# A change to a kernel

A Trainium2 kernel in raw Bass. Each change is traced through the code before it is run; then its result is given, and at the end why.

## The inputs

From the reference program:

~~~python
D_MODEL = 1024
BATCH = 1
SEQ = 512
DEPTH = 1
GRID_W = 64
CTX_LEN = 256
N_HEADS = 8
QK_NOPE_DIM = 128
ROPE_DIM = 64
V_HEAD_DIM = 128
QK_HEAD_DIM = QK_NOPE_DIM + ROPE_DIM
Q_LORA_RANK = 256
KV_LORA_RANK = 128
ROPE_BASE = 10000.0
ATTN_SCALE = QK_HEAD_DIM ** -0.5
Q_BLOCK = 128
POOL_WINDOWS = (2, 4, 8, 16)
POOL_GROUPS = 4
POOL_WIDTH = D_MODEL
POOL_GROUP_DIM = POOL_WIDTH // POOL_GROUPS
N_BRANCHES = 2
KV_IN = KV_LORA_RANK + ROPE_DIM
Q_OFF = KV_IN
POOL_OFF = Q_OFF + Q_LORA_RANK
GATE_OFF = POOL_OFF + POOL_WIDTH
IN_WIDTH = GATE_OFF + N_BRANCHES * D_MODEL
PEER_HEADS = 8
N_KEYS = 128
N_EXPERTS = N_KEYS * N_KEYS
PEER_QDIM = 256
PEER_HALF = PEER_QDIM // 2
PEER_TOPK = 16
TOKEN_CHUNK = 128
EPS = 1e-6
kernel_name = "hybrid_mla_pool_peer_dit_block"
_drawn_inputs = setup_inputs
def setup_inputs(seed: int = 0) -> dict:
    key = jax.random.key(seed)
    ks = jax.random.split(key, 22)
    f32 = jnp.float32
    def nrm(k, shape, scale):
        return jax.random.normal(k, shape, f32) * scale
    def gain(k, shape):
        return 1.0 + 0.1 * jax.random.normal(k, shape, f32)
    return {
        "x": nrm(ks[0], (BATCH, SEQ, D_MODEL), 1.0),
        "c": nrm(ks[1], (BATCH, D_MODEL), 1.0),
        "ctx": nrm(ks[2], (BATCH, CTX_LEN, D_MODEL), 1.0),
        "c_ctx": nrm(ks[3], (D_MODEL,), 1.0),
        "w_ada": nrm(ks[4], (DEPTH, D_MODEL, 6 * D_MODEL), 0.5 * D_MODEL ** -0.5),
        "b_ada": nrm(ks[5], (DEPTH, 6 * D_MODEL), 0.01),
        "g_mix_pre": gain(ks[6], (DEPTH, D_MODEL)),
        "g_mix_post": gain(ks[7], (DEPTH, D_MODEL)),
        "g_ffn_pre": gain(ks[8], (DEPTH, D_MODEL)),
        "g_ffn_post": gain(ks[9], (DEPTH, D_MODEL)),
        "w_in": nrm(ks[10], (DEPTH, D_MODEL, IN_WIDTH), D_MODEL ** -0.5),
        "g_q_lora": gain(ks[11], (DEPTH, Q_LORA_RANK)),
        "w_uq": nrm(ks[12], (DEPTH, Q_LORA_RANK, N_HEADS * QK_HEAD_DIM), Q_LORA_RANK ** -0.5),
        "g_kv_lora": gain(ks[13], (DEPTH, KV_LORA_RANK)),
        "w_ukv": nrm(ks[14], (DEPTH, KV_LORA_RANK, N_HEADS * (QK_NOPE_DIM + V_HEAD_DIM)), KV_LORA_RANK ** -0.5),
        "w_pool": nrm(ks[15], (DEPTH, POOL_GROUPS, POOL_GROUP_DIM, POOL_GROUP_DIM), POOL_GROUP_DIM ** -0.5),
        "pool_scale": gain(ks[16], (DEPTH, POOL_WIDTH)),
        "w_out": nrm(ks[17], (DEPTH, D_MODEL, D_MODEL), D_MODEL ** -0.5),
        "peer_wq": nrm(ks[18], (DEPTH, D_MODEL, PEER_HEADS * PEER_QDIM), D_MODEL ** -0.5),
        "peer_keys": nrm(ks[19], (DEPTH, 2, N_KEYS, PEER_HALF), PEER_HALF ** -0.5),
        "peer_u": nrm(ks[20], (DEPTH, N_EXPERTS, D_MODEL), D_MODEL ** -0.5),
        "peer_v": nrm(ks[21], (DEPTH, N_EXPERTS, D_MODEL), D_MODEL ** -0.5),
    }
def setup_inputs(seed=0):
    import zlib
    import numpy as np
    out = dict(_drawn_inputs(seed))
    spreads = {}
    factors = {'g_q_lora': 3.154}
    for name, (base, spread) in spreads.items():
        noise = np.random.default_rng([zlib.crc32(name.encode()), seed]).standard_normal(out[name].shape)
        drawn = base * np.exp(spread * noise) if base else spread * noise
        out[name] = __import__('jax').numpy.asarray(drawn.astype(out[name].dtype))
    for name, factor in factors.items():
        out[name] = (out[name] * factor).astype(out[name].dtype)
    return out
~~~

## The kernel

This version passes the check below. Parts that the changes do not touch are left out, as marked.

~~~python
import concourse.bass as bass
from concourse import mybir
from contextlib import ExitStack
F32 = mybir.dt.float32
F32R = mybir.dt.float32r
U32 = mybir.dt.uint32
ALU = mybir.AluOpType
ACT = mybir.ActivationFunctionType
AX = mybir.AxisListType
P = 128
D = 1024
KC = D // P
T = 512
TT = T // P
C = 256
CT = C // P
KEYS = T + C
H = 8
KT = KEYS // P
# ... lines 20 to 23 left out
PH = 8
NK = 128
TOPK = 16
EPS = 1e-6
JT = 128
G_TOK = 8
G_BLK = 64
G_FIRST = 44
G_STEPS = G_BLK // G_TOK
G_PIECE = NK // G_STEPS
ADA_W = 256
ADA_PE = 2 * D // ADA_W
# ... lines 36 to 38 left out
R_WPOOL = 28
R_WOUT = R_WPOOL + 2
R_WQ = R_WOUT + KC
R_U = R_WQ + 2 * PH
# ... lines 43 to 54 left out
        self.eng, self.sem, self.n = eng, sem, 0
# ... lines 56 to 60 left out
    def link(self, ins):
        self.add(ins)
        self.sync()
def build(nc, a, out):
    ctx = ExitStack()
    with ctx:
        arena_bytes = nc.sbuf_bytes_remaining // 64 * 64
        ctx.enter_context(nc.sbuf_tensor("arena", [P, arena_bytes // 4], F32))
# ... lines 69 to 81 left out
        sb = Region(0)
        ident = sb("ident", [P, P])
        ones = sb("ones", [P, P])
# ... lines 85 to 89 left out
        modf = sb("modf", [P, 4 * KC])
        a_mix = sb("a_mix", [P, KC, 2])
        a_ffn = sb("a_ffn", [P, KC])
# ... lines 93 to 98 left out
        rs = sb("rs", [P, 8])
# ... lines 100 to 103 left out
        g_row = sb("g_row", [P, 2, D])
        x_sb = sb("x_sb", [P, TT, D])
# ... lines 106 to 108 left out
        ht_hi = sb("ht_hi", [P, KC, T], F32R)
        ht_lo = sb("ht_lo", [P, KC, T], F32R)
        S = sb.at
        over = Region(S - 2 * 4 * KC * T)
        ada_h = [over(f"ada_h{b}", [P, KC, ADA_W]) for b in range(4)]
        sb = Region(S)
# ... lines 115 to 124 left out
        diag = Region(sb.at)("diag", [P, 2, D])
# ... lines 126 to 141 left out
        gates = sb("gates", [P, 2 * KC, T])
        over = Region(sb.at - 4 * 2 * KC * T)
        xn = over("xn", [P, TT + CT, D])
        ctx_sb = over("ctx_sb", [P, CT, D])
# ... lines 146 to 148 left out
        sb = Region(S)
# ... lines 150 to 162 left out
        v_hi = sb("v_hi", [P, KT, P], F32R)
# ... lines 164 to 172 left out
        assert sb.at <= KV_AT, (sb.at, KV_AT)
        sb = Region(S)
# ... lines 175 to 181 stand in the diff
        q_lo = [sb(f"q_lo{b}", [P, T], F32R) for b in range(2)]
        keys_raw = sb("keys_raw", [P, 2, NK])
        keys_hi = sb("keys_hi", [P, 2, NK], F32R)
        keys_lo = sb("keys_lo", [P, 2, NK], F32R)
        sb = Region(S + 4 * TT * 2 * PH * NK + 4 * 4 * T + 3 * 4 * 2 * NK)
# ... lines 187 to 213 left out
        sb = Region(S)
# ... lines 215 to 219 left out
        sb = Region(KEEP_END)
# ... lines 221 to 223 left out
        sb = Region(S)
# ... lines 225 to 229 left out
        ps = ctx.enter_context(nc.psum_tensor("ps", [P, 8, 512], F32))
        def bank(n, w=512):
            return ps[:, n, 0:w]
        def banks2(n, w):
            return ps[:, n:n + 2, :].rearrange("p a b -> p (a b)")[:, 0:w]
        def col(name, n=0):
            at = COL_AT[name] + n
            return cols[:, at:at + 1]
        gh_d = nc.dram_tensor("gelu_scratch", [JT, P, T], F32).ap()
        g_d = nc.dram_tensor("gate_scratch", [T // G_BLK, P, NK, G_BLK], F32).ap()
        def sem(name):
            return ctx.enter_context(nc.semaphore(name))
        cond_in, crow_in, const_in, x_in, keys_in = map(sem, ("cond_in", "crow_in", "const_in", "x_in", "keys_in"))
        ring_in = [sem(f"ring_in{b}") for b in range(2)]
        ring_hi, ring_lo, ring_used = sem("ring_hi"), sem("ring_lo"), sem("ring_used")
# ... lines 245 to 257 left out
        pooled_ready, pooled_hi, pooled_lo, pmix_used = map(
            sem, ("pooled_ready", "pooled_hi", "pooled_lo", "pmix_used"))
        diag_ready, rows_done, rows_ready = sem("diag_ready"), sem("rows_done"), sem("rows_ready")
        wqk_in, wv_in, wqk_hi_s, wqk_lo_s, wv_hi_s, wv_lo_s = map(
            sem, ("wqk_in", "wv_in", "wqk_hi_s", "wqk_lo_s", "wv_hi_s", "wv_lo_s"))
        pj_done, pj_hi, pj_free = sem("pj_done"), sem("pj_hi"), sem("pj_free")
        qr_rotated = sem("qr_rotated")
        s_done, max_ready, exp_ready, prob_ready = map(sem, ("s_done", "max_ready", "exp_ready", "prob_ready"))
        pt_turned, pt_hi_s, pt_lo_s = sem("pt_turned"), sem("pt_hi_s"), sem("pt_lo_s")
# ... lines 267 to 273 stand in the diff
        gh_stored = [sem(f"gh_stored{b}") for b in range(2)]
        g_stored = [sem(f"g_stored{b}") for b in range(2)]
        logits_ready, exp_all, sel_ready, sel_turned = map(sem, ("logits_ready", "exp_all", "sel_ready", "sel_turned"))
        kt_ready, eqj_ready, oh_ready, oh_lo_ready, g_built, g_lo_ready, g_copied = map(
            sem, ("kt_ready", "eqj_ready", "oh_ready", "oh_lo_ready", "g_built", "g_lo_ready", "g_copied"))
        def g_parts():
# ... lines 280 to 286 stand in the diff
                                       ("wq", R_WQ, 2 * PH), ("u", R_U, JT), ("v", R_V, JT)):
                if first <= t0 and t0 + n <= first + count:
                    return a[name], t0 - first
            raise AssertionError(t0)
        @block.sync
        def _(sp):
# ... lines 293 to 296 left out
            def ring_at(t):
                src, off = ring_src(t, 1)
                ring(t, off, src, t % 2, first=t < 2)
            def ada_row_load(c, b):
                if isinstance(c, int) and c < 2:
                    sp.wait_ge(mod_done, c + 1)
                else:
# ... lines 304 to 313 stand in the diff
                for b in range(2):
                    ring(2 * i + 2 + b, 2 * i + 2 + b, a["w_in"], b)
            ring_at(R_GATES)
            ring_at(R_GATES + 1)
            with sp.Fori(0, 7) as i:
# ... lines 319 to 346 left out
            def u_step(half, b):
                j = 2 * half + b
                ring(R_U + 2 + j, j + 2, a["u"], b)
                store_gelu(j, b)
# ... lines 351 to 353 left out
            def g_store(blk, piece, bb):
                sp.wait_ge(g_copied, (blk + 1) * G_STEPS)
                ns = bass.ds(G_PIECE * piece, G_PIECE)
                sp.dma_start(g_d[bass.ds(blk, 1), :, ns, :].rearrange("o p n t -> (o p) n t"),
                             g_blk[bb][:, ns, :]).then_inc(g_stored[bb], 16)
            with sp.Fori(0, T // G_BLK // 2) as q:
                for bb in range(2):
                    with sp.Fori(0, G_STEPS // 2) as i:
# ... lines 362 to 368 stand in the diff
                sp.wait_ge(g_stored[b], 16 * T // G_BLK // 2 * G_STEPS)
                sp.wait_ge(gh_stored[b], 16 * 2)
# ... lines 371 to 378 stand in the diff
            store_gelu(JT - 1, 1)
            for b in range(2):
                sp.wait_ge(gh_stored[b], 16 * JT // 2)
            with sp.Fori(0, JT // 4 - 1) as i:
                for q in range(2):
# ... lines 384 to 386 left out
                    sp.wait_ge(a_ready, 4 * i + 2 * q + 2)
                    pair_load(2 * i + q + 2, q)
# ... lines 389 to 395 stand in the diff
        def _(pool):
            def lo(t, b):
                pool.wait_ge(ring_hi, t + 1)
                nc.gpsimd.tensor_tensor(w_lo[b][:, :], w_raw[b][:, :], w_hi[b][:, :].bitcast(F32),
                                        ALU.subtract).then_inc(ring_lo, 1)
            def head_lo(h):
                pool.wait_ge(wqk_hi_s, h + 1)
                nc.gpsimd.tensor_tensor(wqk_lo[:, :], wqk_raw[:, :], wqk_hi[:, :].bitcast(F32),
                                        ALU.subtract).then_inc(wqk_lo_s, 1)
                pool.wait_ge(wv_hi_s, h + 1)
# ... lines 406 to 411 stand in the diff
                nc.gpsimd.tensor_tensor(hc_lo[:, k, :], ctmp[k % 2][:, :], hc_hi[:, k, :].bitcast(F32),
# ... lines 413 to 427 stand in the diff
                pool.wait_ge(eqj_ready, u + 1)
                nc.gpsimd.tensor_tensor(oh_j[b][:, :, 1, :], eq_j[b][:, :, :],
                                        kt_glo[:, bass.ds(G_TOK * u, G_TOK)].unsqueeze(2).to_broadcast([P, G_TOK, NK]),
                                        ALU.mult).then_inc(oh_lo_ready, 1)
            onehot_lo(0, 0)
            onehot_lo(1, 1)
            with pool.Fori(1, T // G_TOK // 2) as i:
                for b in range(2):
                    lo(R_U + G_FIRST + 2 * i + b, b)
                    onehot_lo(2 * i + b, b)
# ... lines 438 to 443 stand in the diff
            def hi(half, b, first=False):
                act.wait_ge(ring_in[b], 16 * half + 16)
                if not first:
# ... lines 447 to 454 stand in the diff
            act.dma_start(iota[:, :], a["iota"]).then_inc(const_in, 16)
# ... lines 456 to 460 left out
            for n in range(TT + CT):
                src = x_sb[:, n, :] if n < TT else ctx_sb[:, n - TT, :]
                step.add(nc.scalar.activation(xn[:, n, :], src, ACT.Square, accum_out=ss[:, n:n + 1]))
            step.sync()
            act.wait_ge(const_in, 96)
            nc.scalar.activation(std[:, 0:6], ss[:, 0:6], ACT.Sqrt, scale=1.0 / D, bias=col("eps")).then_inc(xstd_ready, 1)
# ... lines 467 to 477 stand in the diff
                    if s and k == 0:
                        act.wait_ge(ct_ready, KC)
                    nc.scalar.activation(dst[:, k, :], xn_t[:, k, t0:t0 + n], ACT.Identity,
                                         scale=a_mix[:, k, s:s + 1], bias=modc[:, k, s:s + 1]).then_inc(ht_hi_ready, 1)
            hi(1, 0)
# ... lines 483 to 516 left out
            nc.scalar.activation(cqn_hi[:, :, :], cq[:, :, :], ACT.Copy).then_inc(split_hi, 1)
            def gate_tile(half, b):
                n = 2 * half + b
                act.wait_ge(ring_used, R_GATES + n + 1)
# ... lines 521 to 529 stand in the diff
                    act.wait_ge(pj_done, before)
                nc.scalar.activation(wqk_hi[:, :], wqk_raw[:, :], ACT.Copy).then_inc(wqk_hi_s, 1)
            def wv_split(h):
                act.wait_ge(wv_in, 16 * h + 16)
                nc.scalar.activation(wv_hi[:, :], wv_raw[:, :], ACT.Copy).then_inc(wv_hi_s, 1)
            def pj(n, dst, src):
                act.wait_ge(pj_done, n + 1)
                nc.scalar.activation(dst, src, ACT.Copy).then_inc(pj_hi, 1)
            def prob_exp(s, qt, first=False):
# ... lines 539 to 541 left out
                nc.scalar.activation(prob[qt % 2][:, :], banks2(2 * (qt % 2), KEYS), ACT.Exp, scale=SCALE,
                                     bias=nmax[:, qt:qt + 1], accum_out=rsum[:, qt:qt + 1]).then_inc(exp_ready, 1)
            def pt_hi_copy(s, qt):
                act.wait_ge(pt_turned, s + 1)
                nc.scalar.activation(pt_hi[:, :, qt * P:(qt + 1) * P], banks2(4, KEYS).rearrange("p (k q) -> p k q", q=P),
# ... lines 547 to 553 stand in the diff
                act.wait_ge(qr_rotated, h + 1)
                nc.scalar.activation(qr_hi[:, :], qr_f[:, :], ACT.Copy).then_inc(pj_hi, 1)
            def k_part(n):
                pj(n + 2, k_hi[:, 0:T], bank(7))
            def k_ctx_part(n):
                pj(n + 3, k_hi[:, T:KEYS], bank(6, C))
            def mrg_hi_copy(h):
                act.wait_ge(mrg_ready, h + 1)
                nc.scalar.activation(ht_hi[:, bass.ds(h, 1), :].rearrange("p o t -> p (o t)"), mrg[:, :],
                                     ACT.Copy).then_inc(pj_hi, 1)
            def head(h, n, head0=False, last=False):
                s = 4 * h
                if not last:
# ... lines 567 to 580 stand in the diff
                if not last:
                    qk_part(h + 1, n + 3)
                    k_part(n + 3)
                pt_hi_copy(s + 3, 3)
                if not last:
# ... lines 586 to 602 stand in the diff
            head(H - 1, 7 * (H - 1) + 3, last=True)
            mrg_hi_copy(H - 1)
            for k in range(KC):
                hi(R_WOUT // 2 + 1 + k // 2, k % 2)
            def y_std(tt):
                if tt < TT - 1:
                    act.wait_ge(y_done, tt + 1)
                else:
                    act.wait_ge(ring_used, R_WQ)
                step.link(nc.scalar.activation(junk[:, :], banks2(2 * tt, D), ACT.Square, accum_out=ss[:, tt:tt + 1]))
# ... lines 613 to 619 stand in the diff
            y_std(0)
            for tt in range(1, TT):
                y_std(tt)
                xm_std(tt - 1)
# ... lines 624 to 630 stand in the diff
            nc.scalar.activation(keys_hi[:, :, :], keys_raw[:, :, :], ACT.Copy).then_inc(keys_hi_s, 1)
            def route(half, b, first=False):
                m = 2 * half + b
                act.wait_ge(ring_used, R_WQ + m + 1)
# ... lines 635 to 692 left out
        def _(dve):
            step = Steps(dve, dve_step)
# ... lines 695 to 697 left out
            for n in range(TT + CT):
                src = x_sb[:, n, :] if n < TT else ctx_sb[:, n - TT, :]
# ... lines 700 to 713 left out
            for k in range(KC):
# ... lines 715 to 717 left out
                v.tensor_scalar(htmp[k % 2][:, :], xn_t[:, k, 0:T], a_mix[:, k, 0:1], modc[:, k, 0:1],
                                ALU.mult, ALU.add).then_inc(htmp_ready, 1)
                v.tensor_scalar(ctmp[k % 2][:, :], xn_t[:, k, T:KEYS], a_mix[:, k, 1:2], modc[:, k, 1:2],
                                ALU.mult, ALU.add).then_inc(htmp_ready, 1)
                dve.wait_ge(htmp_ready, 2 * k + 1)
# ... lines 723 to 731 stand in the diff
            dve.wait_ge(kvq_copied, 3)
            v.tensor_tensor(sq[:, 0:KEYS], ckv[:, :], ckv[:, :], ALU.mult)
            v.tensor_tensor(sq[:, KEYS:KEYS + 2 * T], cq.rearrange("p a t -> p (a t)"), cq.rearrange("p a t -> p (a t)"),
                            ALU.mult).then_inc(sq_ready, 1)
# ... lines 736 to 788 left out
            for n, (m0, name) in enumerate(((0, "g_mix_post"), (3 * KC, "g_ffn_post"))):
                g = cols[:, COL_AT[name]:COL_AT[name] + KC]
                step.add(v.tensor_tensor(gcol[:, n, :], modf[:, m0:m0 + KC], g, ALU.mult))
            step.sync()
            for n in range(2):
# ... lines 794 to 803 stand in the diff
            rot_q = rot[:, 0:T]
            def row_max(s, qt, cnt):
                dve.wait_ge(s_done, s + 1)
                cnt.link(v.tensor_reduce(rowmax[:, qt:qt + 1], banks2(2 * (qt % 2), KEYS), AX.X, ALU.max))
                v.tensor_scalar(nmax[:, qt:qt + 1], rowmax[:, qt:qt + 1], -SCALE, None, ALU.mult).then_inc(max_ready, 1)
            def norm_rows(s, qt, cnt):
                dve.wait_ge(exp_ready, s + 1)
                cnt.link(v.reciprocal(rinv[:, qt:qt + 1], rsum[:, qt:qt + 1]))
                v.tensor_scalar(prob[qt % 2][:, :], prob[qt % 2][:, :], rinv[:, qt:qt + 1], None,
                                ALU.mult).then_inc(prob_ready, 1)
            def pt_lo_part(s, qt):
                dve.wait_ge(pt_hi_s, s + 1)
# ... lines 816 to 833 stand in the diff
                s = 4 * h
                row_max(s, 0, cnt)
                row_max(s + 1, 1, cnt)
# ... lines 837 to 851 stand in the diff
                    pj_lo(n + 5, k_lo[:, 0:T], bank(7), k_hi[:, 0:T])
# ... lines 853 to 865 stand in the diff
            with dve.Fori(1, H - 1) as h:
                cnt = Steps(dve, dve_step)
                cnt.n = h * PER_HEAD + (n0 - PER_HEAD)
# ... lines 869 to 881 stand in the diff
                v.tensor_scalar(xm_n[:, tt, :], x_sb[:, tt, :], rs2[:, tt:tt + 1], None, ALU.mult).then_inc(xmn_ready, 1)
            dve.wait_ge(rows_ready, 2)
            mid(0)
            for tt in range(1, TT):
                mid(tt)
                mid_norm(tt - 1)
# ... lines 888 to 895 stand in the diff
                dve.wait_ge(q_hi_s, m + 1)
                v.tensor_tensor(q_lo[b][:, :], bank(b), q_hi[b][:, :].bitcast(F32), ALU.subtract).then_inc(q_lo_s, 1)
            with dve.Fori(0, PH) as i:
# ... lines 899 to 1023 left out
            with dve.Fori(1, JT // 4) as i:
                for n in range(4):
                    weigh(4 * i + n, i, n % 2, n // 2)
# ... lines 1027 to 1034 stand in the diff
            mm = nc.tensor.matmul
            def mod(c):
                pe.wait_ge(ada_in[c], 16)
                for k in range(KC):
                    ins = mm(ps[0:2, c // 2, (c % 2) * ADA_W:(c % 2 + 1) * ADA_W], silu[:, k, :], ada_pe[c][:, k, :],
                             start=(k == 0), stop=(k == KC - 1))
                ins.then_inc(mod_done, 1)
# ... lines 1042 to 1051 stand in the diff
                return ins
            pe.wait_ge(silu_ready, 1)
# ... lines 1054 to 1057 left out
            for k in range(KC):
                for s, (t0, tn) in enumerate(((0, TT), (TT, CT))):
                    if k >= 2:
                        pe.wait_ge((xt_ready, ct_ready)[s], k - 1)
                    for n in range(tn):
                        ins = nc.tensor.transpose(ps[:, 4 + 2 * (k % 2) + s, n * P:(n + 1) * P],
# ... lines 1064 to 1068 left out
            for m in range(2 * KC):
                if m % 4 == 0:
                    pe.wait_ge(mod_copied, m // 4 + 1)
                ins = nc.tensor.transpose(ps[:, 4, 2 * m:2 * m + 2], mod_row[:, m * P:(m + 1) * P], ident[0:2, 0:2])
            ins.then_inc(mod_turned, 1)
            for t in range(2):
                ring_wait(t)
                for k in range(KC):
                    ks = slice(k * P, (k + 1) * P)
                    for dst, hi_t, lo_t, ready in ((bank(2 * t), ht_hi, ht_lo, ht_lo_ready),
# ... lines 1079 to 1081 left out
                        for q, (w, m) in enumerate(((w_hi[t], hi_t), (w_hi[t], lo_t), (w_lo[t], hi_t))):
                            ins = mm(dst, w[:, ks], m[:, k, :], start=(k == 0 and q == 0), stop=(k == KC - 1 and q == 2))
# ... lines 1084 to 1141 left out
            def values(h, k0, kn, dst):
                pe.wait_ge(wv_lo_s, h + 1)
                for k in range(k0, k0 + kn):
                    ks = slice(k * P, (k + 1) * P)
                    ins = three(dst[:, (k - k0) * P:(k - k0 + 1) * P],
# ... lines 1147 to 1155 left out
            def keys(h):
                wk = slice(4 * P, 5 * P)
                pe.wait_ge(qr_rotated, h + 1)
                three(bank(7), [(wqk_hi[:, wk], wqk_lo[:, wk], kvn_hi[:, 0:T], kvn_lo[:, 0:T])]).then_inc(pj_done, 1)
            def keys_ctx(n):
                wk = slice(4 * P, 5 * P)
                pe.wait_ge(pj_free, n)
                three(bank(6, C), [(wqk_hi[:, wk], wqk_lo[:, wk], kvn_hi[:, T:KEYS], kvn_lo[:, T:KEYS])]).then_inc(pj_done, 1)
            def head(h, n, head0=False, last=False):
# ... lines 1165 to 1180 left out
                if not last:
                    queries(h + 1, n)
                    keys(h + 1)
# ... lines 1184 to 1193 stand in the diff
                if m % 4 == 0:
                    ring_wait(t)
# ... lines 1196 to 1200 left out
                for k in range(2):
                    at = (g % 2) * 512 + k * 256 + half * P
                    for w, x in ((w_hi[b], ht_hi), (w_hi[b], ht_lo), (w_lo[b], ht_hi)):
                        ins = mm(bank(m % 6), w[:, at:at + P], x[:, 2 * g + k, :], start=(q == 0), stop=(q == 5))
# ... lines 1205 to 1221 stand in the diff
            head(H - 1, 7 * (H - 1) + 3, last=True)
            pe.wait_ge(pt_lo_s, 4 * H)
            three(bank(6), [(v_hi[:, k, :], v_lo[:, k, :], pt_hi[:, k, :], pt_lo[:, k, :])
                            for k in range(KT)]).then_inc(pj_done, 1)
            def rows(b, sh, sl, start, stop, done=None):
                for tt in range(TT):
                    ts = slice(tt * P, (tt + 1) * P)
                    for q, (s_, w_) in enumerate(((sh, w_hi[b]), (sh, w_lo[b]), (sl, w_hi[b]))):
                        for dh in range(2):
                            ins = mm(bank(2 * tt + dh), s_[:, ts], w_[:, dh * 512:(dh + 1) * 512],
# ... lines 1232 to 1235 left out
            pe.wait_ge(pj_free, 7 * H)
            for k in range(KC):
                t = R_WOUT + k
                ring_wait(t)
                last = k == KC - 1
# ... lines 1241 to 1257 stand in the diff
                    pe.wait_ge(sc_copied, m - 1)
                for tt in range(TT):
                    ts = slice(tt * P, (tt + 1) * P)
                    ins = three(ps[:, 2 + b, tt * P:(tt + 1) * P],
# ... lines 1262 to 1282 left out
            def gate_matrices(u, b, first=False):
# ... lines 1284 to 1287 left out
                for q in range(G_TOK):
                    ins = mm(ps[:, q // 2, (q % 2) * 2 * NK:(q % 2 + 1) * 2 * NK], oh_i[b][:, q, :],
# ... lines 1290 to 1405 left out
~~~

## The check

Each version is built for the chip and then run in the instruction-level simulator with its race detector on. The run must end, and the outputs must be finite and agree with the reference within bounds. A version can fail by a data race, a semaphore race, a deadlock, NaN or inf, wrong values, a read of memory that it has not written, or a refusal by the build. The simulator fills memory that was never written with NaN and refuses most reads of bytes that still belong to an earlier tile. The race detector takes semaphore waits and drains, with what follows from them, as order. Queue order serves between TensorE's matmuls and transposes, except in the row-tile case below; on another engine it does not order a compute instruction's write after an earlier compute instruction's read, whatever the distance. It also counts as data races, when nothing orders them, two engines on one PSUM bank and 32-partition quadrant, reads included; two matmuls from different row tiles of one tiling mode into one bank and quadrant; and two Pool instructions in which different Q7 cores both read or both write the same 16 partitions, the cores being counted from each operand's start partition. A wait on an engine's compute instruction covers its earlier compute instructions. Most reads of SBUF or PSUM bytes last written under another tensor's name are refused, padding included.

## Change 1, to the kernel above

~~~diff
--- before.py
+++ after.py
@@ -175,7 +175,7 @@
         s_sb = sb("s_sb", [P, TT, 2 * PH, NK])
         xm_n = sb("xm_n", [P, TT, D])
         ytmp = [sb(f"ytmp{b}", [P, D]) for b in range(2)]
-        ftmp = [sb(f"ftmp{b}", [P, T]) for b in range(2)]
+        ftmp = [sb(f"ftmp{b}", [P, T]) for b in range(4)]
         junk = sb("junk", [P, D])
         sb = Region(S + 4 * TT * 2 * PH * NK)
         q_hi = [sb(f"q_hi{b}", [P, T], F32R) for b in range(2)]
@@ -267,7 +267,8 @@
         mrg_ready = sem("mrg_ready")
         y_done, ystd_ready, xmid_ready, xmstd_ready, xmn_ready = map(
             sem, ("y_done", "ystd_ready", "xmid_ready", "xmstd_ready", "xmn_ready"))
-        hf_turned, hf_hi_ready, hf_lo_ready = sem("hf_turned"), sem("hf_hi_ready"), sem("hf_lo_ready")
+        hf_turned, hf_hi_ready, hf_lo_even, hf_lo_odd, ytmp_ready, xmid_even, ftmp_ready = map(
+            sem, ("hf_turned", "hf_hi_ready", "hf_lo_even", "hf_lo_odd", "ytmp_ready", "xmid_even", "ftmp_ready"))
         keys_hi_s, keys_lo_s = sem("keys_hi_s"), sem("keys_lo_s")
         q_hi_s, q_lo_s, sc_done, sc_copied = map(sem, ("q_hi_s", "q_lo_s", "sc_done", "sc_copied"))
         gelu_done = sem("gelu_done")
@@ -280,7 +281,8 @@
             return ps[:, 0:4, :].rearrange("p a x -> p (a x)").rearrange("p (t s n) -> p t s n", s=2, n=NK)
         pair_in = [sem(f"pair_in{b}") for b in range(2)]
         a_ready, a_hi_s, a_lo_s = sem("a_ready"), sem("a_hi_s"), sem("a_lo_s")
-        o_done, ostd_ready, out_ready, out_stored = map(sem, ("o_done", "ostd_ready", "out_ready", "out_stored"))
+        o_done, ostd_ready, otmp_ready, out_even, out_ready, out_stored = map(
+            sem, ("o_done", "ostd_ready", "otmp_ready", "out_even", "out_ready", "out_stored"))
         block = ctx.enter_context(nc.Block())
         def ring_src(t0, n):
             for name, first, count in (("w_in", R_IN, 28), ("w_pool", R_WPOOL, 2), ("w_out", R_WOUT, KC),
@@ -304,10 +306,13 @@
                     sp.wait_ge(modf_done, 2 * c - 2)
                 sp.dma_start(ada[b].rearrange("p k n -> p (k n)"),
                              a["w_ada_r"][bass.ds(c, 1)].rearrange("o p n -> (o p) n")).then_inc(ada_in[b], 16)
+            sp.dma_start(x_sb[:, :, :], a["x"].rearrange("(a p) d -> p a d", p=P)).then_inc(x_in, 16)
+            sp.dma_start(ctx_sb[:, :, :], a["ctx"].rearrange("(a p) d -> p a d", p=P)).then_inc(x_in, 16)
             for c in range(ADA_PE):
                 sp.dma_start(ada_pe[c].rearrange("p k n -> p (k n)"), a["w_ada_c"][c]).then_inc(ada_in[c], 16)
-            ring_at(0)
-            ring_at(1)
+                if c == ADA_PE - 3:
+                    ring_at(0)
+                    ring_at(1)
             ada_row_load(0, 0)
             ada_row_load(1, 1)
             with sp.Fori(0, R_GATES // 2 - 1) as i:
@@ -362,7 +367,7 @@
                         for b in range(2):
                             u_step((G_FIRST + G_STEPS) // 2 + (2 * q + bb) * (G_STEPS // 2) + i, b)
                             g_store(2 * q + bb, 2 * i + b, bb)
-            with sp.Fori((G_FIRST + G_STEPS + T // G_TOK) // 2, JT // 2 - 1) as i:
+            with sp.Fori((G_FIRST + G_STEPS + T // G_TOK) // 2, JT // 2 - 3) as i:
                 u_step(i, 0)
                 u_step(i, 1)
             for b in range(2):
@@ -371,8 +376,10 @@
             def pair_load(p, b):
                 sp.dma_start(gh_in[b][:, :, :], gh_d[bass.ds(2 * p, 2)].rearrange("j p t -> p j t")).then_inc(pair_in[b], 16)
                 sp.dma_start(g_in[b][:, :, :, :], g_d[:, :, bass.ds(2 * p, 2), :].rearrange("k p j t -> p k j t")).then_inc(pair_in[b], 16)
-            pair_load(0, 0)
-            pair_load(1, 1)
+            for p in range(2):
+                pair_load(p, p)
+                for b in range(2):
+                    u_step(JT // 2 - 3 + p, b)
             ring_at(R_V)
             store_gelu(JT - 2, 0)
             ring_at(R_V + 1)
@@ -389,7 +396,7 @@
             ring_at(R_END - 2)
             ring_at(R_END - 1)
             for tt in range(TT):
-                sp.wait_ge(out_ready, tt + 1)
+                sp.wait_ge(out_even if tt % 2 == 0 else out_ready, tt // 2 + 1)
                 sp.dma_start(out[tt * P:(tt + 1) * P, :], x_sb[:, tt, :]).then_inc(out_stored, 16)
             sp.wait_ge(out_stored, 16 * TT)
         @block.gpsimd
@@ -406,6 +413,8 @@
                 nc.gpsimd.tensor_tensor(wv_lo[:, :], wv_raw[:, :], wv_hi[:, :].bitcast(F32),
                                         ALU.subtract).then_inc(wv_lo_s, 1)
             nc.gpsimd.memset(ones[:, :], 1.0).then_inc(ones_ready, 1)
+            lo(0, 0)
+            lo(1, 1)
             for k in range(KC):
                 pool.wait_ge(htmp_ready, 2 * k + 2)
                 pool.wait_ge(ht_hi_ready, 2 * k + 2)
@@ -413,15 +422,28 @@
                                         ALU.subtract).then_inc(hc_lo_ready, 1)
             nc.gpsimd.memset(poolx[:, :, 0:PAD], 0.0)
             nc.gpsimd.memset(poolx[:, :, PAD + T:], 0.0).then_inc(pads_ready, 1)
-            with pool.Fori(0, R_WOUT // 2) as i:
+            with pool.Fori(1, R_WPOOL // 2) as i:
                 lo(2 * i, 0)
                 lo(2 * i + 1, 1)
+            lo(R_WPOOL, 0)
             head_lo(0)
+            lo(R_WPOOL + 1, 1)
             lo(R_WOUT, 0)
             lo(R_WOUT + 1, 1)
             with pool.Fori(1, H) as h:
                 head_lo(h)
-            with pool.Fori(R_WOUT // 2 + 1, (R_U + G_FIRST) // 2 + 1) as i:
+            with pool.Fori(R_WOUT // 2 + 1, R_WQ // 2 + 1) as i:
+                lo(2 * i, 0)
+                lo(2 * i + 1, 1)
+            for tt in range(0, TT, 2):
+                pool.wait_ge(ytmp_ready, tt + 1)
+                nc.gpsimd.tensor_tensor(x_sb[:, tt, :], x_sb[:, tt, :], ytmp[0][:, :], ALU.add).then_inc(xmid_even, 1)
+            for k in range(1, KC, 2):
+                pool.wait_ge(ftmp_ready, k + 1)
+                pool.wait_ge(hf_hi_ready, k + 1)
+                nc.gpsimd.tensor_tensor(ht_lo[:, k, :], ftmp[k % 4][:, :], ht_hi[:, k, :].bitcast(F32),
+                                        ALU.subtract).then_inc(hf_lo_odd, 1)
+            with pool.Fori(R_WQ // 2 + 1, (R_U + G_FIRST) // 2 + 1) as i:
                 lo(2 * i, 0)
                 lo(2 * i + 1, 1)
             def onehot_lo(u, b):
@@ -438,6 +460,9 @@
             with pool.Fori((R_U + G_FIRST + T // G_TOK) // 2, R_END // 2) as i:
                 lo(2 * i, 0)
                 lo(2 * i + 1, 1)
+            for tt in range(0, TT, 2):
+                pool.wait_ge(otmp_ready, tt // 2 + 1)
+                nc.gpsimd.tensor_tensor(x_sb[:, tt, :], x_sb[:, tt, :], ytmp[0][:, :], ALU.add).then_inc(out_even, 1)
         @block.scalar
         def _(act):
             step = Steps(act, act_step)
@@ -447,8 +472,6 @@
                     act.wait_ge(ring_used, 2 * half + b - 1)
                 nc.scalar.activation(w_hi[b][:, :], w_raw[b][:, :], ACT.Copy).then_inc(ring_hi, 1)
             act.dma_start(cond[:, :, :], a["cond"]).then_inc(cond_in, 16)
-            act.dma_start(x_sb[:, :, :], a["x"].rearrange("(a p) d -> p a d", p=P)).then_inc(x_in, 16)
-            act.dma_start(ctx_sb[:, :, :], a["ctx"].rearrange("(a p) d -> p a d", p=P)).then_inc(x_in, 16)
             act.dma_start(cols[:, :], a["cols"]).then_inc(const_in, 16)
             act.dma_start(ident[:, :], a["ident"]).then_inc(const_in, 16)
             act.dma_start(fold[:, :], a["fold"]).then_inc(const_in, 16)
@@ -467,11 +490,11 @@
             for k in range(KC):
                 act.wait_ge(x_turned, 2 * k + 1)
                 nc.scalar.activation(xn_t[:, k, 0:T], bank(4 + 2 * (k % 2)), ACT.Copy).then_inc(xt_ready, 1)
+            hi(0, 0, True)
+            hi(0, 1, True)
             for n in range(4):
                 act.wait_ge(mod_done, 2 * n + 2)
                 nc.scalar.activation(mod_row[:, n * 512:(n + 1) * 512], ps[0:2, n, :], ACT.Copy).then_inc(mod_copied, 1)
-            hi(0, 0, True)
-            hi(0, 1, True)
             act.wait_ge(amix_ready, 2)
             for k in range(KC):
                 for s, (t0, n, dst) in enumerate(((0, T, ht_hi), (T, C, hc_hi))):
@@ -521,9 +544,10 @@
                 nc.scalar.activation(gates[:, bass.ds(n, 1), :].rearrange("p o t -> p (o t)"),
                                      bank(b), ACT.Sigmoid).then_inc(tile_copied, 1)
                 hi(R_GATES // 2 + 1 + half, b)
-            with act.Fori(0, 8) as i:
+            with act.Fori(0, 7) as i:
                 gate_tile(i, 0)
                 gate_tile(i, 1)
+            gate_tile(7, 0)
             def wqk_split(h, before=None):
                 act.wait_ge(wqk_in, 16 * h + 16)
                 if before is not None:
@@ -547,7 +571,7 @@
                                      ACT.Copy).then_inc(pt_hi_s, 1)
             def gate_rows(n):
                 act.wait_ge(rows_done, n + 1)
-                nc.scalar.activation(g_row[:, n, :], banks2(4 * (1 - n), D), ACT.Copy).then_inc(rows_ready, 1)
+                nc.scalar.activation(g_row[:, n, :], banks2(2 + 2 * n, D), ACT.Copy).then_inc(rows_ready, 1)
             def qk_part(h, n):
                 act.wait_ge(pj_done, n + 2)
                 nc.scalar.activation(qn_hi[:, :], bank(6), ACT.Copy).then_inc(pj_hi, 1)
@@ -567,14 +591,14 @@
                     wqk_split(h + 1, 4 if head0 else n)
                 prob_exp(s, 0, head0)
                 prob_exp(s + 1, 1, head0)
+                pt_hi_copy(s, 0)
                 if not head0:
                     mrg_hi_copy(h - 1)
-                pt_hi_copy(s, 0)
                 prob_exp(s + 2, 2)
                 pj(n + 1, v_hi[:, 0:4, :], bank(7).rearrange("p (k v) -> p k v", v=P))
                 pt_hi_copy(s + 1, 1)
+                pj(n + 2, v_hi[:, 4:6, :], bank(6, C).rearrange("p (k v) -> p k v", v=P))
                 prob_exp(s + 3, 3)
-                pj(n + 2, v_hi[:, 4:6, :], bank(6, C).rearrange("p (k v) -> p k v", v=P))
                 if not last:
                     wv_split(h + 1)
                 pt_hi_copy(s + 2, 2)
@@ -586,17 +610,22 @@
                     k_ctx_part(n + 3)
             wqk_split(0)
             wv_split(0)
-            for g in range(4):
+            gate_tile(7, 1)
+            def pooled_split(g):
                 act.wait_ge(pooled_ready, g + 1)
                 nc.scalar.activation(ht_hi[:, 2 * g:2 * g + 2, :], poolx[:, 2 * g:2 * g + 2, PAD:PAD + T],
                                      ACT.Copy).then_inc(pooled_hi, 1)
+            pooled_split(0)
+            gate_rows(0)
+            pooled_split(1)
+            gate_rows(1)
             qk_part(0, 0)
-            hi(R_WOUT // 2, 0)
-            gate_rows(0)
+            pooled_split(2)
+            pooled_split(3)
             k_part(0)
             k_ctx_part(0)
+            hi(R_WOUT // 2, 0)
             hi(R_WOUT // 2, 1)
-            gate_rows(1)
             head(0, 3, head0=True)
             with act.Fori(1, H - 1) as h:
                 head(h, 7 * h + 3)
@@ -613,7 +642,7 @@
                 nc.scalar.activation(std[:, tt:tt + 1], ss[:, tt:tt + 1], ACT.Sqrt, scale=1.0 / D,
                                      bias=col("eps")).then_inc(ystd_ready, 1)
             def xm_std(tt):
-                act.wait_ge(xmid_ready, tt + 1)
+                act.wait_ge(xmid_even if tt % 2 == 0 else xmid_ready, tt // 2 + 1)
                 step.link(nc.scalar.activation(junk[:, :], x_sb[:, tt, :], ACT.Square, accum_out=ss2[:, tt:tt + 1]))
                 nc.scalar.activation(std2[:, tt:tt + 1], ss2[:, tt:tt + 1], ACT.Sqrt, scale=1.0 / D,
                                      bias=col("eps")).then_inc(xmstd_ready, 1)
@@ -624,7 +653,7 @@
             xm_std(TT - 1)
             for k in range(KC):
                 act.wait_ge(hf_turned, k + 1)
-                nc.scalar.activation(ht_hi[:, k, :], bank(k % 4), ACT.Identity, scale=a_ffn[:, k:k + 1],
+                nc.scalar.activation(ht_hi[:, k, :], bank(k), ACT.Identity, scale=a_ffn[:, k:k + 1],
                                      bias=modf[:, KC + k:KC + k + 1]).then_inc(hf_hi_ready, 1)
             act.dma_start(keys_raw[:, :, :], a["keys"]).then_inc(keys_in, 16)
             act.wait_ge(keys_in, 16)
@@ -723,9 +752,6 @@
                 dve.wait_ge(ht_hi_ready, 2 * k + 1)
                 v.tensor_tensor(ht_lo[:, k, :], htmp[k % 2][:, :], ht_hi[:, k, :].bitcast(F32),
                                 ALU.subtract).then_inc(ht_lo_ready, 1)
-            def turned_lo(dst, src, scale, shift, tmp, hi_view):
-                step.link(v.tensor_scalar(tmp, src, scale, shift, ALU.mult, ALU.add))
-                return v.tensor_tensor(dst, tmp, hi_view.bitcast(F32), ALU.subtract)
             dve.wait_ge(ring_used, 2)
             v.tensor_tensor(krt[:, 0:T], bank(2), rot[:, 0:T], ALU.mult)
             v.tensor_tensor(krt[:, T:KEYS], bank(3, C), rot[:, T:KEYS], ALU.mult).then_inc(krt_ready, 1)
@@ -794,10 +820,14 @@
                 for k in range(KC):
                     v.tensor_scalar(diag[:, n, k * P:(k + 1) * P], ident[:, :], gcol[:, n, k:k + 1], None,
                                     ALU.mult).then_inc(diag_ready, 1)
-            for g in range(4):
+            def pooled_part(g):
                 dve.wait_ge(pooled_hi, g + 1)
                 v.tensor_tensor(ht_lo[:, 2 * g:2 * g + 2, :], poolx[:, 2 * g:2 * g + 2, PAD:PAD + T],
                                 ht_hi[:, 2 * g:2 * g + 2, :].bitcast(F32), ALU.subtract).then_inc(pooled_lo, 1)
+            def pooled_mix(m):
+                dve.wait_ge(ring_used, R_WPOOL + m // 4 + 1)
+                v.scalar_tensor_tensor(out=gates[:, KC + m, :], in0=bank(m % 6), scalar=col("pool_scale", m),
+                                       in1=gates[:, KC + m, :], op0=ALU.mult, op1=ALU.mult).then_inc(pmix_used, 1)
             def pj_lo(n, dst, src, hi_view):
                 dve.wait_ge(pj_hi, n + 1)
                 v.tensor_tensor(dst, src, hi_view.bitcast(F32), ALU.subtract).then_inc(pj_free, 1)
@@ -816,18 +846,20 @@
                 q = slice(qt * P, (qt + 1) * P)
                 v.tensor_tensor(pt_lo[:, :, q], banks2(4, KEYS).rearrange("p (k q) -> p k q", q=P),
                                 pt_hi[:, :, q].bitcast(F32), ALU.subtract).then_inc(pt_lo_s, 1)
-            def merge(h, n, cnt):
+            def merge_gated(h, n, cnt):
                 dve.wait_ge(pj_done, n + 1)
                 cnt.link(v.tensor_tensor(mrg[:, :], bank(6), gates[:, bass.ds(h, 1), :].rearrange("p o t -> p (o t)"), ALU.mult))
                 v.tensor_tensor(mrg[:, :], mrg[:, :], gates[:, bass.ds(KC + h, 1), :].rearrange("p o t -> p (o t)"),
                                 ALU.add).then_inc(mrg_ready, 1)
+            def merge_lo(h, n):
                 dve.wait_ge(pj_hi, n + 1)
                 v.tensor_tensor(ht_lo[:, bass.ds(h, 1), :].rearrange("p o t -> p (o t)"), mrg[:, :],
                                 ht_hi[:, bass.ds(h, 1), :].rearrange("p o t -> p (o t)").bitcast(F32),
                                 ALU.subtract).then_inc(pj_free, 1)
-            def qk(h, n):
+            def rotate(h, n):
                 dve.wait_ge(pj_done, n + 1)
                 v.tensor_tensor(qr_f[:, :], bank(7), rot_q, ALU.mult).then_inc(qr_rotated, 1)
+            def qk(h, n):
                 pj_lo(n, qn_lo[:, :], bank(6), qn_hi[:, :])
                 pj_lo(n + 1, qr_lo[:, :], qr_f[:, :], qr_hi[:, :])
             def head(h, n, cnt, head0=False, last=False):
@@ -837,15 +869,19 @@
                 norm_rows(s, 0, cnt)
                 norm_rows(s + 1, 1, cnt)
                 if not head0:
-                    merge(h - 1, n, cnt)
+                    merge_gated(h - 1, n, cnt)
                 pt_lo_part(s, 0)
                 row_max(s + 2, 2, cnt)
+                if not head0:
+                    merge_lo(h - 1, n)
                 pj_lo(n + 1, v_lo[:, 0:4, :], bank(7).rearrange("p (k v) -> p k v", v=P), v_hi[:, 0:4, :])
+                norm_rows(s + 2, 2, cnt)
                 pt_lo_part(s + 1, 1)
-                norm_rows(s + 2, 2, cnt)
                 row_max(s + 3, 3, cnt)
                 pj_lo(n + 2, v_lo[:, 4:6, :], bank(6, C).rearrange("p (k v) -> p k v", v=P), v_hi[:, 4:6, :])
                 pt_lo_part(s + 2, 2)
+                if not last:
+                    rotate(h + 1, n + 3)
                 norm_rows(s + 3, 3, cnt)
                 if not last:
                     qk(h + 1, n + 3)
@@ -853,13 +889,18 @@
                 pt_lo_part(s + 3, 3)
                 if not last:
                     pj_lo(n + 6, k_lo[:, T:KEYS], bank(6, C), k_hi[:, T:KEYS])
+            pooled_part(0)
+            pooled_part(1)
+            rotate(0, 0)
             qk(0, 0)
-            for m in range(KC):
-                dve.wait_ge(ring_used, R_WPOOL + m // 4 + 1)
-                v.scalar_tensor_tensor(out=gates[:, KC + m, :], in0=bank(m % 6), scalar=col("pool_scale", m),
-                                       in1=gates[:, KC + m, :], op0=ALU.mult, op1=ALU.mult).then_inc(pmix_used, 1)
+            pooled_part(2)
+            pooled_part(3)
             pj_lo(2, k_lo[:, 0:T], bank(7), k_hi[:, 0:T])
+            for m in range(4):
+                pooled_mix(m)
             pj_lo(3, k_lo[:, T:KEYS], bank(6, C), k_hi[:, T:KEYS])
+            for m in range(4, KC):
+                pooled_mix(m)
             head(0, 3, step, head0=True)
             PER_HEAD = 9
             n0 = step.n
@@ -869,13 +910,19 @@
                 head(h, 7 * h + 3, cnt)
             step.n = n0 + (H - 2) * PER_HEAD
             head(H - 1, 7 * (H - 1) + 3, step, last=True)
-            merge(H - 1, 7 * H + 3 - 4, step)
+            merge_gated(H - 1, 7 * H - 1, step)
+            merge_lo(H - 1, 7 * H - 1)
             def mid(tt):
                 dve.wait_ge(ystd_ready, tt + 1)
                 step.link(v.reciprocal(rs[:, tt:tt + 1], std[:, tt:tt + 1]))
-                step.link(v.scalar_tensor_tensor(out=ytmp[tt % 2][:, :], in0=banks2(2 * tt, D), scalar=rs[:, tt:tt + 1],
-                                                 in1=g_row[:, 0, :], op0=ALU.mult, op1=ALU.mult))
-                v.tensor_tensor(x_sb[:, tt, :], x_sb[:, tt, :], ytmp[tt % 2][:, :], ALU.add).then_inc(xmid_ready, 1)
+                if tt >= 2:
+                    dve.wait_ge(xmid_even if tt % 2 == 0 else xmid_ready, tt // 2)
+                v.scalar_tensor_tensor(out=ytmp[tt % 2][:, :], in0=banks2(2 * tt, D), scalar=rs[:, tt:tt + 1],
+                                       in1=g_row[:, 0, :], op0=ALU.mult, op1=ALU.mult).then_inc(ytmp_ready, 1)
+                if tt % 2 == 1:
+                    dve.wait_ge(ytmp_ready, tt + 1)
+                if tt % 2 == 1:
+                    v.tensor_tensor(x_sb[:, tt, :], x_sb[:, tt, :], ytmp[tt % 2][:, :], ALU.add).then_inc(xmid_ready, 1)
             def mid_norm(tt):
                 dve.wait_ge(xmstd_ready, tt + 1)
                 step.link(v.reciprocal(rs2[:, tt:tt + 1], std2[:, tt:tt + 1]))
@@ -888,8 +935,14 @@
             mid_norm(TT - 1)
             for k in range(KC):
                 dve.wait_ge(hf_hi_ready, k + 1)
-                turned_lo(ht_lo[:, k, :], bank(k % 4), a_ffn[:, k:k + 1], modf[:, KC + k:KC + k + 1],
-                          ftmp[k % 2][:, :], ht_hi[:, k, :]).then_inc(hf_lo_ready, 1)
+                if k >= 4:
+                    dve.wait_ge(hf_lo_odd if k % 2 else hf_lo_even, (k - 4) // 2 + 1)
+                v.tensor_scalar(ftmp[k % 4][:, :], bank(k), a_ffn[:, k:k + 1], modf[:, KC + k:KC + k + 1],
+                                ALU.mult, ALU.add).then_inc(ftmp_ready, 1)
+                if k % 2 == 0:
+                    dve.wait_ge(ftmp_ready, k + 1)
+                    v.tensor_tensor(ht_lo[:, k, :], ftmp[k % 4][:, :], ht_hi[:, k, :].bitcast(F32),
+                                    ALU.subtract).then_inc(hf_lo_even, 1)
             dve.wait_ge(keys_hi_s, 1)
             v.tensor_tensor(keys_lo[:, :, :], keys_raw[:, :, :], keys_hi[:, :, :].bitcast(F32), ALU.subtract).then_inc(keys_lo_s, 1)
             def q_part(m, b):
@@ -1027,8 +1080,14 @@
             for tt in range(TT):
                 dve.wait_ge(ostd_ready, tt + 1)
                 step.link(v.reciprocal(rs[:, tt:tt + 1], std[:, tt:tt + 1]))
-                step.link(v.scalar_tensor_tensor(out=ytmp[tt % 2][:, :], in0=banks2(2 * tt, D), scalar=rs[:, tt:tt + 1],
-                                                 in1=g_row[:, 1, :], op0=ALU.mult, op1=ALU.mult))
+                if tt == 2:
+                    dve.wait_ge(out_even, 1)
+                ins = v.scalar_tensor_tensor(out=ytmp[tt % 2][:, :], in0=banks2(2 * tt, D), scalar=rs[:, tt:tt + 1],
+                                             in1=g_row[:, 1, :], op0=ALU.mult, op1=ALU.mult)
+                if tt % 2 == 0:
+                    ins.then_inc(otmp_ready, 1)
+                    continue
+                step.link(ins)
                 v.tensor_tensor(x_sb[:, tt, :], x_sb[:, tt, :], ytmp[tt % 2][:, :], ALU.add).then_inc(out_ready, 1)
         @block.tensor
         def _(pe):
@@ -1042,10 +1101,12 @@
             def ring_wait(t):
                 pe.wait_ge(ring_hi, t + 1)
                 pe.wait_ge(ring_lo, t + 1)
-            def project(b, dst, hi_t, lo_t, n):
+            def project(b, dst, hi_t, lo_t, n, fresh=False):
                 q = 0
                 for k in range(KC):
                     ks = slice(k * P, (k + 1) * P)
+                    if fresh:
+                        pe.wait_ge(hf_lo_odd if k % 2 else hf_lo_even, k // 2 + 1)
                     for w, m in ((w_hi[b], hi_t), (w_hi[b], lo_t), (w_lo[b], hi_t)):
                         ins = mm(dst, w[:, ks], m[:, k, :], start=(q == 0), stop=(q == 3 * KC - 1))
                         q += 1
@@ -1184,10 +1245,15 @@
                 turn(s + 3, 3)
                 if not last:
                     keys_ctx(n + 4)
+            for n in range(2):
+                pe.wait_ge(diag_ready, (n + 1) * KC)
+                for q in range(2):
+                    ins = mm(bank(2 + 2 * n + q), ones[:, :], diag[:, n, q * 512:(q + 1) * 512], start=True, stop=True)
+                ins.then_inc(rows_done, 1)
             pe.wait_ge(split_lo, 3)
             queries(0)
             pe.wait_ge(tile_copied, 24)
-            for m in range(KC):
+            def pooled_branch(m):
                 g, half = m // 2, m % 2
                 t = R_WPOOL + g // 2
                 b = t % 2
@@ -1205,17 +1271,16 @@
                         q += 1
                 if m % 4 == 3:
                     ins.then_inc(ring_used, 1)
-            pe.wait_ge(pmix_used, 6)
-            for n in range(2):
-                if n == 1:
-                    pe.wait_ge(pmix_used, KC)
-                for q in range(2):
-                    ins = mm(bank(4 * (1 - n) + q), ones[:, :], diag[:, n, q * 512:(q + 1) * 512], start=True, stop=True)
-                ins.then_inc(rows_done, 1)
-                if n == 0:
-                    keys(0)
-                    keys_ctx(1)
+            pooled_branch(0)
+            pooled_branch(1)
+            keys(0)
             pe.wait_ge(rows_ready, 2)
+            pooled_branch(2)
+            pooled_branch(3)
+            keys_ctx(1)
+            for m in range(4, KC):
+                pooled_branch(m)
+            pe.wait_ge(pmix_used, KC)
             head(0, 3, head0=True)
             with pe.Fori(1, H - 1) as h:
                 head(h, 7 * h + 3)
@@ -1241,17 +1306,14 @@
                 rows(t % 2, ht_hi[:, k, :], ht_lo[:, k, :], k == 0, last, y_done if last else None)
             pe.wait_ge(xmn_ready, TT)
             for k in range(KC):
-                if k >= 4:
-                    pe.wait_ge(hf_lo_ready, k - 3)
                 for tt in range(TT):
-                    ins = nc.tensor.transpose(ps[:, k % 4, tt * P:(tt + 1) * P], xm_n[:, tt, k * P:(k + 1) * P], ident[:, :])
+                    ins = nc.tensor.transpose(ps[:, k, tt * P:(tt + 1) * P], xm_n[:, tt, k * P:(k + 1) * P], ident[:, :])
                 ins.then_inc(hf_turned, 1)
-            pe.wait_ge(hf_lo_ready, KC)
             def q_tile(m, b, first=False):
                 ring_wait(R_WQ + m)
                 if not first:
                     pe.wait_ge(q_lo_s, m - 1)
-                project(b, bank(b), ht_hi, ht_lo, T).then_inc(ring_used, 1)
+                project(b, bank(b), ht_hi, ht_lo, T, fresh=first and m == 0).then_inc(ring_used, 1)
             def score_tile(m, b, first=False):
                 pe.wait_ge(q_lo_s, m + 1)
                 if not first:
~~~

### Trace

1. Hunks in order.
- `ftmp` grows from 2 to 4 buffers.
- `hf_lo_ready` becomes `hf_lo_even`/`hf_lo_odd`; new `ytmp_ready`, `xmid_even`, `ftmp_ready`, `otmp_ready`, `out_even`.
- SP: x and ctx loads moved here; `ring_at(0)`, `ring_at(1)` after c=5; two `u_step` pairs moved behind `pair_load`; stores wait `out_even`/`out_ready`.
- Pool: `lo(0,0)`, `lo(1,1)` early; `head_lo(0)` between `lo(28)` and `lo(29)`; new adds on `x_sb`; odd `ht_lo` rows; final even adds.
- ACT: x loads removed; `hi(0,*)` before the mod copies; `gate_tile(7,1)` after the weight splits; `gate_rows` reads banks 2-3, 4-5; head reordered; `pooled_split` interleaved; `xm_std` waits; `bank(k)`.
- DVE: `turned_lo` removed; `pooled_part`, `pooled_mix`, `merge_gated`, `merge_lo`, `rotate` split out and reordered; `mid`, ftmp loop and output loop share work with Pool.
- PE: `fresh` waits in `project`; rows matmuls moved ahead of `queries(0)`; `pooled_branch` interleaved with `keys(0)`, `keys_ctx(1)`; transposes into bank k; `hf_lo_ready` waits removed.

2. `ftmp` adds 2×2 KiB per partition and moves `junk` up 4 KiB. The region bases are left out, so no total can be formed.

3. Early ring tiles. `hi(0,0,True)` waits `ring_in[0]>=16`; SP issues `ring_at(0)` with `first=True`, before `ada_row_load`, which waits `mod_done`. Pool's `lo(0,0)` waits `ring_hi>=1`, which ACT gives before it needs `amix_ready`. No cycle forms. Pool covers tiles 0,1; 2..27; 28, 29; 30, 31; 32..39 (`Fori(16,20)`, R_WQ=38); then 40 onward: each once, in order.

4. ACT `gate_tile(7,0)`: n=14, then `hi(R_GATES//2+8,0)`. With 16 gate tiles ending at 28, R_GATES=12, so this is tile 28; `gate_tile(7,1)` gives tile 29. Pool does `lo(28)`, `head_lo(0)`, `lo(29)`; ACT does hi 28, `wqk_split(0)`, `wv_split(0)`, hi 29. The orders match.

5. Rows matmuls. `pe.wait_ge(diag_ready, (n + 1) * KC)`: 8 then 16, matching 2×8 increments. They write banks 2,3 then 4,5. Some earlier readers of those banks sit in left-out lines (ACT 483-516, DVE 736-788); `diag` is written after the DVE ones. Gate tiles use `bank(b)`, banks 0,1, so no clash there. `diag` aliases a region whose other tenants are left out.

6. Do the row banks collide with the pooled branch? `pooled_branch(0)`, `(1)` write banks 0,1 after `tile_copied>=24`. `pe.wait_ge(rows_ready, 2)` precedes `pooled_branch(2)`, so banks 2-5 are free. m=6,7 reuse banks 0,1; the wait on `pmix_used` would stand in lines 1196-1200, left out and unchanged.

7. Deadlock in the prologue? PE order: rows, queries(0), pb0, pb1, keys(0), pb2, pb3, keys_ctx(1), pb4-7. DVE: pooled_part 0,1, rotate, qk, pooled_part 2,3, `pj_lo(2)`, mix 0-3, `pj_lo(3)`, mix 4-7. pb0-3 need g=0,1, done first. `keys(0)` waits `qr_rotated>=1`. Mix 0-3 wait `ring_used>=29`, given at m=3. `keys_ctx(1)` waits `pj_free>=1`, after the bank 6 read of `qn_lo`. `hi(15,0)` (tile 30) waits `ring_used>=29` after `k_ctx_part(0)`; `hi(15,1)` waits 30, given at m=7. All can be met. `keys(0)` writes bank 7 after its only reader, `rotate`.

8. `pooled_mix(0)` reads bank 0 while PE writes bank 6, then 4, 5: different banks. `pooled_mix(4)` waits `ring_used>=30`. PE's `head(0)` starts after `pmix_used>=8`. Closed.

9. Head, bank 6. `merge_gated` reads bank 6 after `pj_done>=n+1`. ACT's `mrg_hi_copy` gives `pj_hi` n+1, `merge_lo` gives `pj_free` n+1; increment orders on ACT and DVE are unchanged (merge, v 0:4, v 4:6, qn, qr, k, kctx). `mrg_hi_copy` now follows `pt_hi_copy(s,0)`; DVE's `pt_lo_part(s,0)` comes before `merge_lo`: no cycle, since, of this head's signals, turn(s) needs only `prob_ready` s+1. `PER_HEAD = 9`: 4+4+1 links still. `7*H-1` = 55 = `7*H+3-4`.

10. `pj(n+2)` before `prob_exp(s+3,3)` on ACT: the second values call on PE must not wait for `prob_ready` s+4. Its place in lines 1165-1180 is left out; the passing DVE order put `pj_lo(n+2)` and `pt_lo_part(s+2)` before `norm_rows(s+3)`, so it does not. `prob_exp(s+3)` writes `prob[1]`; its guards are in 539-541, left out.

11. `rotate(h+1,n+3)` before `norm_rows(s+3)` waits `pj_done>=n+4`, from `queries(h+1)`, which PE issues before `turn(s + 3, 3)`. The write of `qr_f` follows ACT's earlier read through `pj_hi` waits of the previous `qk`, and DVE's own read through later links. Bank 7's ACT reader `pj(n+1)` precedes it through `pj_lo(n+1)`.

12. `mid`. tt=0: `ytmp[0]`, `ytmp_ready`=1; Pool adds, `xmid_even`=1. tt=1: self wait 2, add, `xmid_ready`=1. tt=2: waits `xmid_even>=1`, then overwrites `ytmp[0]`; Pool waits `ytmp_ready>=3`. tt=3: waits `xmid_ready>=1`. `xm_std` waits tt//2+1 on the matching semaphore; `mid_norm` follows `xmstd_ready`. Pool reaches these adds after `lo(39)`: `hi` for tile 39 waits `ring_used>=38`, in ACT's loop before `y_std`. No cycle. Pool operands are SBUF, all starting at partition 0.

13. Transposes into banks 0-7 after `xmn_ready>=4`. Banks 6,7 were read by ACT `y_std(3)` and DVE `mid(3)`, both before `mid_norm(3)`, whose link covers them. DVE reads `bank(k)` after `hf_hi_ready>=k+1`, so never together with ACT.

14. ftmp loop. k=4 overwrites `ftmp[0]` after `hf_lo_even>=1`; k=5 `hf_lo_odd>=1` (k=1); k=6 even 2; k=7 odd 2 (k=3). Pool waits `ftmp_ready>=k+1` and `hf_hi_ready`. Its write of `ht_lo` follows PE's earlier reads through `y_done`/`ring_used` and ACT. `ht_lo` is F32R; Pool already writes `w_lo`, `hc_lo` and `wqk_lo` in this way, whose declarations are left out.

15. Removed `pe.wait_ge(hf_lo_ready, KC)`: does `q_tile(0)` write bank 0 too early? Its first matmul waits `hf_lo_even>=1`, after the ACT and DVE reads of bank 0. At k=6 it waits even 4, at k=7 odd 4, which follows `ftmp_ready>=8`: every bank read is over before bank 1 or the score banks. `q_hi`, `q_lo` and `keys_*` overlay the first 11 KiB of `xm_n` (16 KiB), not `ftmp`; `keys_raw` loads after ACT waited `hf_turned>=8`. `m == 0` is evaluated only when `first` holds; the calls are left out.

16. SP `u_step`: the loop ends at half 60; halves 61, 62 follow `pair_load`, which reads j=0..3, stored long before. The kept wait `gh_stored[b]>=32` covers j 0..3 provided the stores on one semaphore are serialised in `store_gelu`, left out. Whether `gh_in`/`g_in` overlay buffers still live for u tiles 122-127 depends on left-out regions.

17. Output. tt=0: `otmp_ready`=1, Pool adds, `out_even`=1; tt=2 waits it, `otmp_ready`=2. tt=1,3 give `out_ready` 1,2. The `ytmp[1]` rewrite at tt=3 follows the tt=1 add through the reciprocal's link. SP waits tt//2+1 on the matching semaphore.

18. No printed line shows a fault. The riskiest visible new access is PE's write of bank 0 in `q_tile(0)`, closed by `pe.wait_ge(hf_lo_odd if k % 2 else hf_lo_even, k // 2 + 1)`. Remaining exposure lies in unseen aliasing for the earlier `pair_load` and rows matmuls. The forecast is a pass.

Verdict before the run: it passes the check (chance of passing: 62 in 100).

### Result

The version passed the check.

## Why change 1 passed

A near version failed with a data race:

~~~text
PsumBankConflict: PSUM bank conflict (core 0): Activation READ(ps) and the earlier DVE READ(ps) both use PSUM bank 0, partitions 0-31, and nothing orders them: the earlier instruction is DVE instruction #399 and engine Activation is only synchronized with DVE instructions through #398.
[cut]
~~~

From that version to this one:

~~~diff
--- before.py
+++ after.py
@@ -935,5 +935,5 @@
             mid_norm(TT - 1)
             for k in range(KC):
-                dve.wait_ge(hf_turned, k + 1)
+                dve.wait_ge(hf_hi_ready, k + 1)
                 if k >= 4:
                     dve.wait_ge(hf_lo_odd if k % 2 else hf_lo_even, (k - 4) // 2 + 1)
@@ -942,5 +942,4 @@
                 if k % 2 == 0:
                     dve.wait_ge(ftmp_ready, k + 1)
-                    dve.wait_ge(hf_hi_ready, k + 1)
                     v.tensor_tensor(ht_lo[:, k, :], ftmp[k % 4][:, :], ht_hi[:, k, :].bitcast(F32),
                                     ALU.subtract).then_inc(hf_lo_even, 1)
~~~

The weak place is the FFN split. After PE's transposes into `ps[:, k, ...]`, both ACT (`activation(ht_hi[:, k, :], bank(k), ...)`) and DVE (`tensor_scalar(ftmp[k % 4][:, :], bank(k), ...)`) read the same bank. The deciding rule is that two engines on one PSUM bank and quadrant must be ordered, reads included. The message applies it. The Trainium skill, "PSUM — Partial Sum Buffer", reports it measured on trn2: a ScalarE read with a VectorE read raises `PSUM_COLLISION`, and the readers mostly get wrong data.

`dve.wait_ge(hf_hi_ready, k + 1)` at the head of the loop keeps it right. ACT's read carries that increment, so DVE reads bank k only after ACT has finished. The same line protected `bank(k % 4)` in the original kernel.

The near version had `dve.wait_ge(hf_turned, k + 1)` there. That orders DVE after PE only, and ACT waits on the same count. Its `hf_hi_ready` wait came after the PSUM read and only for even k, guarding the SBUF read of `ht_hi`. The message names an Activation read and DVE instruction #399 on bank 0, which fits these two reads at k=0: `bank(k)` is bank 0 there, and these waits are the only lines in which the two versions differ.

The near version on a chip is not run, and the simulator pass settles nothing about the chip.

The trace in hindsight. Step 13 closed the risk that the near version exposes: "DVE reads `bank(k)` after `hf_hi_ready>=k+1`". Step 18 ranked the `q_tile(0)` write of bank 0 as riskiest instead; no run tests that access without its wait.

Several steps rested on left-out lines or a guess: 2 (region bases), 4 (R_GATES=12 inferred), 5 (earlier bank readers, `diag` aliasing), 6 (the `pmix_used` wait), 9 ("turn(s) needs only `prob_ready` s+1"), 10 (place of the second values call), 14 (declarations), 15 (`q_tile` calls) and 16 (`store_gelu`, `gh_in`/`g_in` overlay). The pass settles these for the build and the simulator: space fits, and no race, stale read or deadlock arose.

To carry over. When a change rewrites a loop in which ACT and DVE both read one quadrant of a PSUM bank that PE filled, check that something orders the second reader's PSUM read after the first reader's, such as a wait on the first reader's increment or on that of a later compute instruction of its engine. A wait on PE's semaphore alone leaves the two reads unordered.
